# A change to a kernel

A Trainium2 kernel in raw Bass. Each change is traced through the code before it is run; then its result is given, and at the end why.

## The inputs

From the reference program:

~~~python
D_MODEL = 1024
BATCH = 1
SEQ = 512
DEPTH = 1
CHUNK = 64
N_META = 16
Q_BLOCK = 128
HEAD_DIM = 64
ROPE_DIM = HEAD_DIM // 4
ROPE_THETA = 500000.0
SB_HEADS = 8
DSA_HEADS = 8
KV_LATENT = 128
NOPE_DIM = HEAD_DIM - ROPE_DIM
IDX_HEADS = 8
IDX_DIM = 64
TOPK_MAX = 256
N_GROUPS = 4
EXP_PER_GROUP = 8
N_EXPERTS = N_GROUPS * EXP_PER_GROUP
TOP_E = 2
D_EXPERT = 512
EXPERT_BLOCK = 128
NORM_EPS = 1e-6
SB_W = SB_HEADS * HEAD_DIM
DSA_W = DSA_HEADS * HEAD_DIM
SPLITS = (SB_W, SB_W, SB_W, DSA_W, KV_LATENT, ROPE_DIM, IDX_HEADS * IDX_DIM, IDX_DIM, IDX_HEADS, D_MODEL, D_MODEL)
IN_WIDTH = 3 * SB_W + DSA_W + KV_LATENT + ROPE_DIM + IDX_HEADS * IDX_DIM + IDX_DIM + IDX_HEADS + 2 * D_MODEL
D_MIX = D_MODEL
CONV_CH = D_MIX // 2
CONV_GROUPS = 8
CONV_K = 3
N_HEADS = 8
N_KV_HEADS = 2
ATTN_WIDTH = N_HEADS * HEAD_DIM
KV_WIDTH = N_KV_HEADS * HEAD_DIM
IN_WIDTH_2 = 3 * CONV_CH + ATTN_WIDTH + 2 * KV_WIDTH
WINDOW = 128
BLOCK = 128
N_BUCKETS = 32
MAX_DISTANCE = 128
def setup_inputs(seed=0):
    out = dict(first_inputs(seed))
    for name, value in second_inputs(seed + 1).items():
        if name != "x":
            out[name + "_2"] = value
    return out
def setup_inputs(seed=0):
    import zlib
    import numpy as np
    out = dict(_drawn_inputs(seed))
    spreads = {}
    factors = {'b_group': 2.943,
     'b_router': 2.982,
     'q_norm_g_2': 4.786,
     'k_norm_g_2': 4.656,
     'sinks_2': 200.0}
    for name, (base, spread) in spreads.items():
        noise = np.random.default_rng([zlib.crc32(name.encode()), seed]).standard_normal(out[name].shape)
        drawn = base * np.exp(spread * noise) if base else spread * noise
        out[name] = jnp.asarray(drawn.astype(out[name].dtype))
    for name, factor in factors.items():
        out[name] = (out[name] * factor).astype(out[name].dtype)
    return out
~~~

## The kernel

This version passes the check below. Parts that the changes do not touch are left out, as marked.

~~~python
import numpy as np
import concourse.bass as bass
from concourse import mybir
from concourse.alu_op_type import AluOpType as ALU
from contextlib import ExitStack
from functools import partial
F32 = mybir.dt.float32
F32R = mybir.dt.float32r
U32 = mybir.dt.uint32
I32 = mybir.dt.int32
F16 = mybir.dt.float16
ACT = mybir.ActivationFunctionType
AX = mybir.AxisListType.X
# ... lines 14 to 20 left out
        self.sem, self.by, self.n, self.at, self.total = sem, by, 0, {}, None
# ... lines 22 to 40 left out
    def then_inc(self, sem, value):
        return self
# ... lines 43 to 47 left out
    def wait_ge(self, sem, value):
        if value > self.seen.get(id(sem), 0):
            self.seen[id(sem)] = value
            if not self.counting:
                self.eng.wait_ge(sem, value)
# ... lines 53 to 93 left out
O_WORK = 47360
# ... lines 95 to 107 left out
        self.ac = counter(name + "_act") if "ac" in has else None
        self.dv = counter(name + "_dve") if "dv" in has else None
        self.po = counter(name + "_pool") if "po" in has else None
# ... lines 111 to 120 left out
def build(nc, A, ctx):
    with nc.sbuf_tensor("arena", [128, ARENA], F32) as AR:
        pass
    PS = ctx.enter_context(nc.psum_tensor("psum", [128, 8, 512], F32))
# ... lines 125 to 131 left out
    def alias(off, words):
        if (off, words) not in names:
            with ExitStack() as before:
                if off:
                    before.enter_context(nc.sbuf_tensor(f"before_{off}_{words}", [128, off], F32))
# ... lines 137 to 141 left out
    def at(off, n):
        return AR[:, off:off + n]
    def at3(off, a, b):
        return AR[:, off:off + a * b].rearrange("p (a b) -> p a b", a=a)
    def short(off, n):
        return AR[:, off:off + n // 2].bitcast(F16)
# ... lines 148 to 152 left out
    CST = at(O_CST, C_N)
# ... lines 154 to 161 left out
    IO = CST[:, C_IOTA:C_IOTA + 128]
# ... lines 163 to 168 left out
    OW = O_WORK
# ... lines 170 to 340 left out
    def split_upper(ac, i):
        raw, there = proj_raw(i)
# ... lines 343 to 346 left out
    def split_lower(dv, i):
        raw, there = proj_raw(i)
# ... lines 349 to 483 left out
    def proj_dv(dv):
        step[0] = 0
# ... lines 486 to 490 left out
        def pair(x):
# ... lines 492 to 584 left out
    S = Stage(counter, "stick", "pe ac dv po")
# ... lines 586 to 693 left out
        ac.activation(e, e, ACT.Exp, scale=-1.0).then_inc(*S.ac())
        ac.wait_ge(*S.ac.now())
        ac.activation(e, e, ACT.Ln, bias=1.0).then_inc(*S.ac(*name))
# ... lines 697 to 720 left out
    step = [0]
    def sums(dv, count):
        for _ in range(count):
# ... lines 724 to 766 left out
        po.affine_select(out=x, in_=x, pattern=[[1, 128]], compare_op=ALU.is_gt, fill=0.0,
                         base=0, channel_multiplier=-1).then_inc(*S.po(*name))
# ... lines 769 to 807 left out
    def sparse_pe(pe):
# ... lines 809 to 826 left out
        def index(n):
            nk, np_, w = keys_of(n)
            for j in range(4):
                for i in range(np_):
                    for x in range(2):
                        p0, b = 64 * x, 2 * x + i
                        claim(b)
                        ins = pe.matmul(PS[:, b, 0:w], QI[p0:p0 + 64, j, 128 * n:128 * n + 128],
                                        (KID if x else KIX)[p0:p0 + 64, i * w:i * w + w], True, True)
                        if i == np_ - 1:
                            ins.then_inc(*D.pe("index", n, 2 * j + x))
                        bank[b] = D.ac["index", n, 2 * j + x]
# ... lines 839 to 889 left out
    def sparse_ac(ac):
# ... lines 891 to 898 left out
        def index(n):
            nk, np_, w = keys_of(n)
            for h in range(8):
                b = 2 * (h % 2)
                if n or h > 1:
                    ac.wait_ge(*(D.dv["score", n, h - 2] if h > 1 else D.dv["score", n - 1, h + 6]))
                ac.wait_ge(*D.pe["index", n, h])
                ac.activation(RS[h % 2][:, 0:nk].rearrange("p (a b) -> p a b", a=np_), PS[:, b:b + np_, 0:w], ACT.Relu).then_inc(
                    *D.ac("index", n, h))
# ... lines 908 to 912 left out
        before = None
        for n in range(4):
            nk, _, _ = keys_of(n)
# ... lines 916 to 945 left out
    def sparse_dv(dv):
        def view(n, x):
            nk, np_, _ = keys_of(n)
# ... lines 949 to 961 left out
        def best(n):
            nk, _, _ = keys_of(n)
# ... lines 964 to 979 left out
        for _ in best(0):
            pass
        before = None
# ... lines 983 to 1049 left out
    def split_up(ac, i):
        raw, there, kk = up_raw(i)
# ... lines 1052 to 1055 left out
    def split_rest(dv, i):
        raw, there, kk = up_raw(i)
# ... lines 1058 to 1326 left out
        def own():
            dv.wait_ge(*R.dv.now())
# ... lines 1329 to 1453 left out
        po.indirect_dma_start(out=XR[g % 2], out_offset=None, in_=xu,
                              in_offset=bass.IndirectOffsetOnAxis(ap=XI[:, g:g + 1].bitcast(U32), axis=0),
                              bounds_check=T - 1, oob_is_err=False).then_inc(*d_x[g % 2]("x", g))
    def store_y(po, s, x, inc):
        po.indirect_dma_start(out=yb, out_offset=bass.IndirectOffsetOnAxis(ap=YI[:, s:s + 1].bitcast(U32), axis=0),
                              in_=YS[x], in_offset=None, bounds_check=4 * T + 127, oob_is_err=False).then_inc(*inc)
# ... lines 1460 to 1472 left out
    def place(i, kk):
# ... lines 1474 to 1735 left out
    def combine_ac(ac):
        def first(n):
# ... lines 1738 to 1758 left out
    X = XT[:, :, META:TK]
# ... lines 1760 to 1813 left out
        def own():
            dv.wait_ge(*FN.dv.now())
# ... lines 1816 to 1843 left out
        def own():
            dv.wait_ge(*FN.dv.now())
# ... lines 1846 to 1891 left out
    def splits_ac(ac):
        made = [0]
        def ahead(j):
            while made[0] < min(j, 26):
                i = made[0]
                made[0] += 1
                raw, there = mix_raw(i)
# ... lines 1899 to 1903 left out
    def splits_dv(dv):
        made = [0]
        def ahead(j):
            while made[0] < min(j, 26):
                i = made[0]
                made[0] += 1
                raw, there = mix_raw(i)
# ... lines 1911 to 1920 left out
    def mix_pe(pe):
        final_pe(pe)
        before = [None] * 8
# ... lines 1924 to 1926 left out
        def product(j, b, ks, rows, there):
# ... lines 1928 to 1977 left out
        def turned(n):
            kc0, _ = width(n)
# ... lines 1980 to 1990 left out
        def values(n):
            kc0, _ = width(n)
# ... lines 1993 to 2041 left out
        def there(k):
# ... lines 2043 to 2049 left out
        before[3] = F.dv["score", 3]
# ... lines 2051 to 2058 left out
        before[0], before[1], before[2], before[6] = F.dv["mean", 3], F.dv["normed", 3], F.dv["normed", 3], F.ac["y square", 3]
# ... lines 2060 to 2077 left out
    def mix_ac(ac):
# ... lines 2079 to 2094 left out
        def exponentials(n):
            kc0, _ = width(n)
# ... lines 2097 to 2102 left out
        def turned(n):
            kc0, _ = width(n)
# ... lines 2105 to 2172 left out
    def mix_dv(dv):
        ahead = splits_dv(dv)
        def own():
            dv.wait_ge(*F.dv.now())
# ... lines 2177 to 2195 left out
        def score(n):
# ... lines 2197 to 2206 left out
            dv.tensor_reduce(ST[:, 0:8], sc, AX, ALU.max, negate=True).then_inc(*F.dv())
# ... lines 2208 to 2211 left out
        def turned(n):
            kc0, _ = width(n)
# ... lines 2214 to 2239 left out
        def split(r):
            for y in range(2):
                v = parts(YZ[y], 2)[:, :, :, 128 * r:128 * r + 128]
                dv.wait_ge(*F.ac["y split", r, y])
                dv.tensor_tensor(v[:, 1], YT2[:, 2 * y:2 * y + 2, 128 * r:128 * r + 128], v[:, 0].bitcast(F32),
                                 ALU.subtract).then_inc(*(F.dv("y split", r) if y else F.dv()))
        def conv_split(i):
            v = parts(HCR[i], 2)
            dv.wait_ge(*F.ac["conv split", i])
            dv.tensor_tensor(v[:, 1], YC[:, 2 * i:2 * i + 2, :], v[:, 0].bitcast(F32), ALU.subtract).then_inc(
# ... lines 2250 to 2301 left out
    N3, K = Stage(counter, "norm3", "pe ac dv"), Stage(counter, "keys", "pe ac dv")
    d_keys, d_xs, d_hl, d_hrest, d_xl = (dma_counter(x) for x in ("keys", "xs", "hl", "hrest", "xl"))
    H2 = at3(OW, 8, T)
    KEYS = at3(O_TEMP + 1536, 16, 128)
    xs = nc.dram_tensor("xs", [128, 8, 512], F32, kind="Internal").ap()
    hs = nc.dram_tensor("hs", [128, 8, 512], F32, kind="Internal").ap()
    DT, SMALL_T = 320, 64
# ... lines 2309 to 2314 stand in the diff
    OG = [O_TEMP, 0]
    assert o <= 2 * O_TEMP
# ... lines 2317 to 2332 stand in the diff
    SF3 = TI[:, 0:2].rearrange("p n h k -> p (n h k)").rearrange("p (h k) -> p h k", h=16)
    EQ3 = [x.rearrange("p (h k i) -> p h k i", h=4, k=16) for x in (at(O_IT, 1024), at(O_IT + 1536 + 1024 + 128 + 512, 1024))]
    NUM3 = PI[2].rearrange("p h k -> p (h k)")
# ... lines 2336 to 2345 left out
    NUM2 = at(OW + 4096, 128)
    NUMF = at(OW + 4352, 128)
    PX2 = at(OW + 4224, 128)
    EQS = [short(x, 2048).rearrange("p (s g a t) -> p s g a t", s=2, g=4, t=2) for x in (OW, OW + 2048, O_IT)]
# ... lines 2350 to 2360 stand in the diff
    FH = [alias(O_TEMP + 9216 + 1024 * k, 1024) for k in range(5)] + [alias(O_EQ + 1024 * k, 1024) for k in range(3)]
    WQH = [alias(O_TEMP, 1024), alias(O_EQ + 3072, 1024)]
    o = O_TEMP + 9216 + 5 * 1024
# ... lines 2364 to 2367 left out
    FP = [at(RING + 2048 + DT * i, DT) for i in range(6)] + [at(DT * i, DT) for i in range(2)]
    es = nc.dram_tensor("es", [128, 8 * DT], F32, kind="Internal").ap()
    FIRST_IN = ((0,), (1, 2), (3, 4), (5, 6), (7,))
    FIRST_SPLIT = {4: 0, 6: 1, 7: 2, 10: 3, 11: 4, 13: 5, 14: 6}
    d_fu = [dma_counter(f"first{i}") for i in range(5)]
# ... lines 2373 to 2382 left out
    def norm3_sums(pe, i):
        pe.wait_ge(*N3.ac["square", i])
        for n in range(4):
            first = i == 0 and n == 0
            ins = pe.matmul(PS[:, 3, 0:4] if first else PS[:, 3, n:n + 1], SQ8[i][:, 128 * n:128 * n + 128],
                            CST[:, C_SEL + 127:C_SEL + 131] if first else NEG[:, 0:1], first, i == 7 and n == 3)
# ... lines 2389 to 2392 left out
    def keys_sp(sp):
# ... lines 2394 to 2399 left out
        for x, those in enumerate(FIRST_IN):
            if x:
                sp.wait_ge(*K.pe["q", x - 1, 3])
# ... lines 2403 to 2405 left out
        wait_all(sp, K)
        sp.wait_ge(*d_xs["hs"])
        sp.wait_ge(*Y.ac["out", 5])
        sp.dma_start(out=es[:, 0:6 * DT], in_=at(RING + 2048, 6 * DT)).then_inc(*d_es())
        sp.wait_ge(*Y.ac["out", 7])
        sp.dma_start(out=es[:, 6 * DT:8 * DT], in_=at(0, 2 * DT)).then_inc(*d_es())
    def keys_pe(pe):
        def scores(c):
            i, f = c // 4, c % 4
            pe.wait_ge(*K.ac["q", i, f])
            if i:
                pe.wait_ge(*K.ac["s", c - 4])
            if c == 0:
                pe.wait_ge(*d_keys.end())
            for n in range(4):
                ins = pe.matmul(PS[:, 4 + f, 128 * n:128 * n + 128], QP[i % 2][:, f, 128 * n:128 * n + 128],
                                KEYS[:, c, :], True, True)
            ins.then_inc(*K.pe("s", c))
        pe.wait_ge(*N3.dv["scale"])
        over_rows(pe, 4, RR[:, 0:4]).then_inc(*N3.pe("scale"))
        for c in range(16):
            i, f = c // 4, c % 4
            if i:
                pe.wait_ge(*K.ac["q", i - 1, f])
            w = [x[:, :].rearrange("p (k b) -> p k b", k=8) for x in (WQH[c % 2], query_lower(c))]
            pe.wait_ge(*Y.ac["wq", c])
            for k in range(8):
                pe.wait_ge(*Y.ac["rows", k])
                pe.matmul(PS[:, f, :], w[0][:, k, :], query_rows(k)[:, 0, :], k == 0, False)
            pe.wait_ge(*Y.po["wq", c])
            for k in range(8):
                pe.matmul(PS[:, f, :], w[1][:, k, :], query_rows(k)[:, 0, :], False, False)
            for k in range(8):
                pe.wait_ge(*K.dv["rows", k])
                ins = pe.matmul(PS[:, f, :], w[0][:, k, :], query_rows(k)[:, 1, :], False, k == 7)
            ins.then_inc(*K.pe("q", i, f))
# ... lines 2442 to 2444 left out
        for u in range(8):
            pe.wait_ge(*Y.po["lower", u])
            if u > 2:
                pe.wait_ge(*Y.ac["out", u - 3])
            else:
                pe.wait_ge(*K.ac["q", 3, u])
            w = [x[u][:, :].rearrange("p (k b) -> p k b", k=8) for x in (FUH, FUL)]
            for k in range(8):
                hv = query_rows(k)[:, :, 0:DT]
                for i, (x, y) in enumerate(THREE):
                    ins = pe.matmul(PS[:, u % 3, 0:DT], w[x][:, k, :], hv[:, y, :], k == 0 and i == 0, k == 7 and i == 2)
            ins.then_inc(*Y.pe("product", u))
        wait_all(pe, K)
        pe.wait_ge(*d_xs["hs"])
    def out_first(ac, u):
        ac.wait_ge(*Y.pe["product", u])
        ac.activation(FP[u], PS[:, u % 3, 0:DT], ACT.Copy).then_inc(*Y.ac("out", u))
    def keys_ac(ac):
        def scores(c):
            if c > 1:
                ac.wait_ge(*K.dv["best", c - 2])
            ac.wait_ge(*K.pe["s", c])
            ac.activation(SS[c % 2], PS[:, 4 + c % 4, :].rearrange("p (a b) -> p a b", a=4), ACT.Copy).then_inc(*K.ac("s", c))
        def first_split(u):
            ac.wait_ge(*first_there(u))
            ac.activation(FUH[u][:, :], at(FU[u] + 1024, 1024), ACT.Copy).then_inc(*Y.ac("upper", u))
# ... lines 2471 to 2513 left out
    def keys_dv(dv):
        def own():
            dv.wait_ge(*K.dv.now())
# ... lines 2517 to 2520 left out
        def pairs(h):
            return [(CU[:, n, :], CV[:, n, :], TV[:, n, h, :], TI[:, n, h, :]) for n in range(4)]
        def top16(items, *name):
            own()
            for src, _, v, _ in items:
                dv.max(v[:, 0:8], src).then_inc(*K.dv())
            own()
            for src, _, v, x in items:
                dv.max_index(x[:, 0:8].bitcast(U32), v[:, 0:8], src).then_inc(*K.dv())
            for src, tmp, v, _ in items:
                dv.match_replace(tmp, v[:, 0:8], src, -3.0e38).then_inc(*K.dv())
            own()
            for _, tmp, v, _ in items:
                dv.max(v[:, 8:16], tmp).then_inc(*K.dv())
            own()
            for k, (_, tmp, v, x) in enumerate(items):
                dv.max_index(x[:, 8:16].bitcast(U32), v[:, 8:16], tmp).then_inc(
                    *(K.dv(*name) if k == len(items) - 1 else K.dv()))
# ... lines 2539 to 2546 left out
        for k in range(8):
            dv.wait_ge(*Y.ac["rows", k])
            dv.scalar_tensor_tensor(query_rows(k)[:, 1], H2[:, k, :], MOD[:, 24 + k:25 + k], query_rows(k)[:, 0].bitcast(F32),
                                    ALU.add, ALU.subtract).then_inc(*K.dv("rows", k))
        for c in range(16):
            dv.wait_ge(*K.ac["s", c])
# ... lines 2553 to 2555 left out
            if c > 2 and c % 2:
                dv.wait_ge(*Y.po["sums", c // 2 - 1])
                cands = pairs(c // 2 - 1)
            mine = [(SS[c % 2][:, n, :], TM[:, n, :], SV[:, n, c, :], SI[:, n, c, :]) for n in range(4)]
            top16(mine + cands, "best", c)
        top16(sums(7), "best", 16)
        own()
        dv.tensor_copy(SF, SI.bitcast(U32)).then_inc(*K.dv("index"))
        wait_all(dv, K)
    def keys_po(po):
        def query_rest(c):
            po.wait_ge(*Y.ac["wq", c])
            po.tensor_tensor(query_lower(c)[:, :], query_raw(c), WQH[c % 2][:, :].bitcast(F32), ALU.subtract).then_inc(
                *Y.po("wq", c))
        def first_rest(u):
            po.wait_ge(*Y.ac["upper", u])
            po.tensor_tensor(FUL[u][:, :], at(FU[u] + 1024, 1024), FUH[u][:, :].bitcast(F32), ALU.subtract).then_inc(
                *Y.po("lower", u))
        def sums(h):
            po.wait_ge(*K.dv["best", 2 * h + 1])
            pair_sums(po, h, lambda last: Y.po("sums", h) if last else Y.po())
# ... lines 2577 to 2587 left out
        wait_all(po, K)
        po.wait_ge(*d_xs["hs"])
    G = Stage(counter, "gather", "pe ac dv po")
    d_gd = [[dma_counter(f"gd{i}{j}") for j in range(4)] for i in range(2)]
    d_small = dma_counter("small")
    d_first = dma_counter("first")
    SPL = [alias(2048 * i, 2048) for i in range(5)]
    FB = 10240 + 2048
    GG_W = 2 * DT + SMALL_T
    assert FB + 8 * DT <= FB + 3072 == 15360
# ... lines 2598 to 2600 left out
    H2R = at3(o, 8, DT)
    GSL = [o + 4 * DT * i for i in range(2)]; o += 8 * DT
# ... lines 2603 to 2608 left out
    HSR = [alias(o + 4 * DT * i, 4 * DT) for i in range(4)]; o += 16 * DT
# ... lines 2610 to 2615 left out
    o = OW
    GE = [at(o + DT * i, DT) for i in range(3)]; o += 3 * DT
# ... lines 2618 to 2620 left out
    ROWS_OF = [at(x, 1024) for x in [o, o + 1024] + rows]
    H2S = at3(o, 8, 512 - DT)
    assert o + 2048 <= 52624
    LEAD = 2
    QUADS_OF = (32, 32, 16)
    FIRST = (0, 32, 64, 80)
# ... lines 2627 to 2633 stand in the diff
    def tile_of(q4):
        return min(q4 // 32, 2)
    def g_of(m):
        w = 4 * QUADS_OF[m]
        return AR[:, OG[m % 2]:OG[m % 2] + 128 * w].rearrange("p (a t r) -> p a t r", a=32, r=4)
# ... lines 2639 to 2644 stand in the diff
        there = PS[:, 6, 256:512] if n == 1 else PS[:, 7, 0:256]
        return there.bitcast(F16).rearrange("p (s t) -> p s t", s=4)
    def of_oct(o8):
        m = tile_of(2 * o8)
# ... lines 2649 to 2662 stand in the diff
                ins = pe.transpose(turned16(n)[:, s, :], (IAB16 + WHL)[s], ID16)
# ... lines 2664 to 2669 stand in the diff
            for x4 in range(QUADS_OF[m]):
                q4 = FIRST[m] + x4
                o8, b = q4 // 2, q4 % 6
                i = o8 % NB
# ... lines 2674 to 2677 left out
                    pe.wait_ge(*G.ac["g", q4 - 6])
                for x in range(4):
                    t = 4 * (q4 % 2) + x
                    for part in (UPW, LOW):
# ... lines 2682 to 2690 stand in the diff
            if n == 2:
                ac.wait_ge(*G.dv["pxs"])
                ac.activation(PXS, PXS, ACT.Exp).then_inc(*G.ac("pxs"))
        def weighted(o8):
# ... lines 2695 to 2697 left out
            for x in range(2):
                ac.activation(UPW[i][:, 3, :, x], EQS[i][:, 0, 3, :, x], ACT.Copy, scale=WSC[:, 0, o8, x:x + 1]).then_inc(
                    *(G.ac("hot", o8) if x and not low else G.ac()))
            for x in range(low):
# ... lines 2702 to 2711 stand in the diff
            for x4 in range(QUADS_OF[m]):
                q4 = FIRST[m] + x4
                if q4 % 2 == 0 and q4 // 2 + LEAD < OCTS:
                    weighted(q4 // 2 + LEAD)
# ... lines 2716 to 2721 left out
                ac.activation(g_of(m)[:, :, 4 * x4:4 * x4 + 4, :], PS[:, q4 % 6, :].rearrange("p (x a r) -> p a x r", x=4, r=4),
                              ACT.Copy, scale=1.0 / ONE16).then_inc(*G.ac("g", q4))
                if q4 == EARLY_SPLIT:
                    split_act(ac, 0)
# ... lines 2726 to 2781 stand in the diff
            own()
            dv.reciprocal(SMX, SMX).then_inc(*G.dv())
            yield
            own()
            dv.tensor_tensor(PX, PX, SMX.unsqueeze(2).to_broadcast([128, 8, 16]), ALU.mult).then_inc(*G.dv())
            yield
            flat = PX.rearrange("p h k -> p (h k)")
            own()
            dv.tensor_scalar(WHL[0], flat, ONE16, None, ALU.mult).then_inc(*G.dv())
# ... lines 2791 to 2819 stand in the diff
            yield
            dv.wait_ge(*G.pe["turn", n])
            t0, w = 128 * n, 4 * QUADS_OF[n]
            if n == 2:
                dv.tensor_copy(IDXT.bitcast(U32), PS[:, 7, 448:512]).then_inc(*G.dv())
# ... lines 2825 to 2831 stand in the diff
            dv.wait_ge(*G.dv["it", m])
            if o8 >= NB:
                dv.wait_ge(*G.pe["g", 2 * (o8 - NB) + 1])
            for s in range(2):
                dv.tensor_tensor(EQS[i][:, s], IO2.rearrange("p (a t) -> p a t", t=2).unsqueeze(1).to_broadcast([128, 4, 128, 2]),
                                 there[:, s].unsqueeze(2).to_broadcast([128, 4, 128, 2]), ALU.is_equal).then_inc(
                    *(G.dv("eq8", o8) if s else G.dv("first8", o8)))
# ... lines 2839 to 2848 stand in the diff
        equal(0)
        equal(1)
        weighted(0)
        for m in range(3):
            for x4 in range(QUADS_OF[m]):
# ... lines 2854 to 2859 left out
                n, step = chosen_in(q4)
                if step == 0:
                    following = choice(n)
                next(following, None)
                if q4 == ROWS_AT:
                    dv.wait_ge(*d_hl["h"])
                    for y in range(4):
                        hv = hs_parts(y)
                        dv.wait_ge(*G.ac["h", y])
# ... lines 2869 to 2886 stand in the diff
            for x4 in range(QUADS_OF[m]):
                q4 = FIRST[m] + x4
                if q4 % 2 == 0 and q4 // 2 + LEAD < OCTS:
# ... lines 2890 to 2896 stand in the diff
    AHEAD = 3
    UNITS = dense_units()
    LOOP, TAIL = UNITS[:-3], (125, 126, 127)
# ... lines 2900 to 2910 left out
    ROWS_IN_TURN = []
# ... lines 2912 to 2918 left out
    def unit(kind, x):
        return UNITS.index((kind, x))
# ... lines 2921 to 2925 left out
    def g_piece(sp, p):
        sp.dma_start(out=at(GSL[p % 2], 4 * DT), in_=gd[:, p].rearrange("p t r -> p (t r)")).then_inc(*ring[3 + p % 2]("g", p))
    def g_slice(x):
        return at(GSL[(x // 4) % 2], 4 * DT).rearrange("p (t r) -> p t r", r=4)[:, :, x % 4]
    TURNED_ROWS = [at(O_TEMP + 2048 + 1024 * i, 1024) for i in range(3)]
    def dense_sp(sp):
        def write(m, q, t0=0, n=None):
            n = 4 * QUADS_OF[m] if n is None else n
            a0 = 2 if m == 2 and q == 0 else 8 * q
            last = t0 + n == 4 * QUADS_OF[m]
            sp.dma_start(out=gd[:, a0:8 * q + 8, 128 * m + t0:128 * m + t0 + n, :], in_=g_of(m)[:, a0:8 * q + 8, t0:t0 + n, :]).then_inc(
# ... lines 2937 to 2942 left out
        sp.dma_start(out=H2R, in_=hs[:, :, 0:DT]).then_inc(*d_hl("h"))
# ... lines 2944 to 2960 left out
        sp.dma_start(out=at(FB, 8 * DT), in_=es).then_inc(*d_first())
# ... lines 2962 to 2967 left out
        sp.dma_start(out=H2S, in_=hs[:, :, DT:512]).then_inc(*d_hrest("rest"))
# ... lines 2969 to 2995 left out
        sp.dma_start(out=out[:, :, DT:T], in_=X[:, :, DT:T]).then_inc(*d_out())
        for n in (0, 2, 1):
            t0, t1 = 128 * n, min(128 * n + 128, DT)
            for h in range(2):
                sp.wait_ge(*E.dv["x", n, 4 * h + 3])
                sp.dma_start(out=out[:, 4 * h:4 * h + 4, t0:t1], in_=X[:, 4 * h:4 * h + 4, t0:t1]).then_inc(*d_out())
# ... lines 3002 to 3006 left out
    def dense_po(po):
# ... lines 3008 to 3010 left out
        for i, (kind, k, c) in enumerate(ROWS_IN_TURN):
# ... lines 3012 to 3018 left out
            if i >= len(ROWS_OF):
                was, before, _ = ROWS_IN_TURN[i - len(ROWS_OF)]
# ... lines 3021 to 3144 left out
    def dense_ac(ac):
        def split(j):
            split_act(ac, j)
        def product(x):
# ... lines 3149 to 3161 left out
        product(2)
        product(3)
        upper(1, gated(1))
        for x in range(4, 8):
            product(x)
            if x < 6:
                upper(x - 2, gated(x - 2))
        for j, (kind, x) in enumerate(UNITS):
# ... lines 3170 to 3177 left out
            if kind == "u":
# ... lines 3179 to 3182 left out
                ac.activation(e, PS[:, 7, 0:DT], ACT.Gelu_apprx_tanh).then_inc(*E.ac("gelu", x))
# ... lines 3184 to 3197 left out
    def dense_dv(dv):
        def split(j):
# ... lines 3200 to 3203 left out
            dv.tensor_tensor(s[:, 1024:2048], at(RAW[(j // 2) % 3] + 1024 * (j % 2), 1024), s[:, 0:1024].bitcast(F32),
                             ALU.subtract).then_inc(*E.dv("split", j))
# ... lines 3206 to 3210 left out
        def product(x):
            e, p = at(FB + DT * x, DT), x // 4
            dv.wait_ge(*E.ac["gelu", x])
            dv.tensor_tensor(e[:, 256:DT], e[:, 256:DT], g_of(2)[:, p, :, x % 4], ALU.mult).then_inc(*E.dv())
            dv.wait_ge(*ring[3 + p]["g", p])
            dv.tensor_tensor(e[:, 0:256], e[:, 0:256], at3(G_FIRST[p], 256, 4)[:, :, x % 4], ALU.mult).then_inc(*E.dv("weighted", x))
        def lower(x, e):
            gg = gg_of(x)
            dv.wait_ge(*E.ac["gg", x])
            dv.tensor_tensor(gg[:, 1, :], e, gg[:, 0, :].bitcast(F32), ALU.subtract).then_inc(*E.dv("gg", x))
        def choice():
            def own():
                dv.wait_ge(*E.dv.now())
            ti = TI[:, 3].bitcast(U32)
            weights = PXS.rearrange("p (h k) -> p h k", h=8)
            io16 = IO[:, 0:16].unsqueeze(1).unsqueeze(1).to_broadcast([128, 4, 16, 16])
            dv.tensor_scalar(PI[3].bitcast(U32), ti, 3, None, ALU.logical_shift_right).then_inc(*E.dv())
            dv.tensor_scalar(PI[1].bitcast(U32), ti, 2, None, ALU.logical_shift_right).then_inc(*E.dv())
            yield
            own()
            dv.tensor_copy(PI[0], PI[3].bitcast(U32)).then_inc(*E.dv())
            dv.tensor_copy(PI[1], PI[1].bitcast(U32)).then_inc(*E.dv())
            dv.tensor_copy(PI[2], ti).then_inc(*E.dv())
            yield
            own()
            dv.tensor_scalar(PI[0], PI[0], -1.0, 0.0, ALU.add, ALU.max).then_inc(*E.dv())
            own()
            dv.scalar_tensor_tensor(PI[0], PI[1], -6.0, PI[0], ALU.add, ALU.max).then_inc(*E.dv())
            yield
            own()
            dv.scalar_tensor_tensor(PI[0], PI[2], -48.0, PI[0], ALU.add, ALU.max).then_inc(*E.dv())
            own()
            dv.tensor_scalar(PI[1], PI[0], 8.0, 8.0, ALU.mult, ALU.add).then_inc(*E.dv())
            dv.tensor_scalar(PI[3], PI[0], 4.0, 24.0, ALU.mult, ALU.add).then_inc(*E.dv())
            yield
            own()
            dv.scalar_tensor_tensor(PI[1], PI[0], 16.0, PI[1], ALU.mult, ALU.min).then_inc(*E.dv())
            own()
            dv.scalar_tensor_tensor(PI[3], PI[0], 48.0, PI[3], ALU.add, ALU.min).then_inc(*E.dv())
            yield
            own()
            dv.tensor_tensor(PI[1], PI[1], PI[3], ALU.min).then_inc(*E.dv())
            own()
            dv.tensor_tensor(PI[1], PI[2], PI[1], ALU.subtract).then_inc(*E.dv())
            yield
            dv.tensor_reduce(SMX, weights, AX, ALU.add).then_inc(*E.dv())
# ... lines 3257 to 3259 left out
            dv.tensor_tensor(weights, weights, SMX.unsqueeze(2).to_broadcast([128, 8, 16]), ALU.mult).then_inc(*E.dv())
            yield
            for i, (s, h) in enumerate(PARTS):
                eq = EQ3[i % 2]
                own()
                dv.tensor_tensor(eq, io16, PI[s][:, h:h + 4].unsqueeze(3).to_broadcast([128, 4, 16, 16]),
# ... lines 3266 to 3272 stand in the diff
                yield
            own()
            dv.scalar_tensor_tensor(NUM3, IAB[0], 128.0, IAB[1], ALU.mult, ALU.add).then_inc(*E.dv())
            own()
            dv.tensor_copy(IDX.bitcast(U32), NUM3).then_inc(*E.dv("idx", 3))
            yield
        split(0)
        wait_all(dv, G)
        product(0)
        split(1)
        product(1)
        lower(0, at(FB, DT))
        product(2)
        lower(1, at(FB + DT, DT))
        split(2)
        product(3)
        for x in range(4, 8):
            if x < 6:
                lower(x - 2, at(FB + DT * (x - 2), DT))
            product(x)
        third = choice()
        for j, (kind, x) in enumerate(UNITS):
# ... lines 3295 to 3298 left out
            if j == 0:
                dv.wait_ge(*d_hrest["rest"])
                dv.tensor_copy(H2T2.rearrange("p (k c t) -> p k c t", k=8, c=2),
                               H2S[:, :, 0:FEW].unsqueeze(2).to_broadcast([128, 8, 2, FEW])).then_inc(*E.dv("twice"))
# ... lines 3303 to 3308 left out
            for k in FEW_DOTS.get(j, []):
                row, there = rows_of("few dot", k, 0)
                dv.wait_ge(*E.ac["few rows"])
                dv.wait_ge(*there)
                dv.tensor_tensor_reduce(row, row, H2T2, 1.0, 0.0, ALU.mult, ALU.add, Z2[:, k:k + 1]).then_inc(*E.dv("few dot", k))
            for k in DOTS.get(j, []):
                row, there = rows_of("dot", k, 0)
                dv.wait_ge(*E.ac["rows"])
                dv.wait_ge(*there)
                dv.tensor_tensor_reduce(row, row, H2T, 1.0, 0.0, ALU.mult, ALU.add, ZS[:, k:k + 1]).then_inc(*E.dv("dot", k))
            for k in SUMS.get(j, []):
                row, there = rows_of("sum", k, 0)
                dv.wait_ge(*there)
# ... lines 3322 to 3338 left out
            if j + 2 in ROUND:
# ... lines 3340 to 3343 left out
                dv.scalar_tensor_tensor(W32[r % 4], IO[:, 0:32].unsqueeze(1).to_broadcast([128, 2, 32]), float(r),
                                        WT.rearrange("p (c j) -> p c j", c=2)[:, :, r:r + 1].to_broadcast([128, 2, 32]),
                                        ALU.is_equal, ALU.mult).then_inc(*E.dv("w32", r))
            if j in FOLD:
# ... lines 3348 to 3350 left out
                for k in range(8):
                    c = 128 * (k % 4)
                    src = PS[:, 6, c + 64 * (k // 4):c + 64 * (k // 4) + 64] if few else PS[:, 6 + k // 4, c:c + 128]
                    dst = X[:, k, DT:DT + FEW] if few else X[:, k, DT + FEW:T]
# ... lines 3355 to 3359 left out
        def folded(n):
            dv.wait_ge(*E.pe["turned", n])
            for k in range(8):
                if n == 2:
                    src, dst = PS[:, 4, 64 * k:64 * k + 64], X[:, k, 256:DT]
# ... lines 3365 to 3502 left out
~~~

## The check

Each version is built for the chip and then run in the instruction-level simulator with its race detector on. The run must end, and the outputs must be finite and agree with the reference within bounds. A version can fail by a data race, a semaphore race, a deadlock, NaN or inf, wrong values, a read of memory that it has not written, or a refusal by the build. The simulator fills memory that was never written with NaN and refuses most reads of bytes that still belong to an earlier tile. The race detector takes semaphore waits and drains, with what follows from them, as order. Queue order serves between TensorE's matmuls and transposes, except in the row-tile case below; on another engine it does not order a compute instruction's write after an earlier compute instruction's read, whatever the distance. It also counts as data races, when nothing orders them, two engines on one PSUM bank and 32-partition quadrant, reads included; two matmuls from different row tiles of one tiling mode into one bank and quadrant; and two Pool instructions in which different Q7 cores both read or both write the same 16 partitions, the cores being counted from each operand's start partition. A wait on an engine's compute instruction covers its earlier compute instructions. Most reads of SBUF or PSUM bytes last written under another tensor's name are refused, padding included.

## Change 1, to the kernel above

~~~diff
--- before.py
+++ after.py
@@ -2309,6 +2309,7 @@
     gd = nc.dram_tensor("gd", [128, 32, DT, 4], F32, kind="Internal").ap()
     o = O_TEMP + 1536
     o += 2048
+    O_QP = o
     QP = [at3(o + 2048 * i, 4, T) for i in range(2)]; o += 4096
     SS = [at3(o + 512 * i, 4, 128) for i in range(2)]; o += 1024
     TM = at3(o, 4, 128); o += 512
@@ -2317,16 +2318,18 @@
     o = 2 * O_TEMP
     SV = at(o, 1024).rearrange("p (n h k) -> p n h k", n=4, h=16); o += 1024
     SI = at(o, 1024).rearrange("p (n h k) -> p n h k", n=4, h=16); o += 1024
-    SF = at(o, 1024).rearrange("p (n h k) -> p n h k", n=4, h=16); o += 1024
+    SF = short(o, 1024).rearrange("p (n h k) -> p n h k", n=4, h=16); o += 1024
     CU, CV = at3(o, 4, 64), at3(o + 256, 4, 64); o += 512
     O_EQ = o
-    EQ = [at(o + 2048 * i, 2048).rearrange("p (h k i) -> p h k i", h=8, k=16) for i in range(2)]; o += 4096
-    EQ_FIRST = [q.rearrange("p a b -> p (a b)").rearrange("p (h k i) -> p h k i", h=8, k=16) for q in QP]
+    o += 4096
+    OWN, EQ = ([[short(x + y + 1024 * i, 2048).rearrange("p (i a) -> p i a", i=16) for i in range(2)] for x in (O_QP, O_EQ)]
+               for y in (0, 2048))
     O_IT = o
     o += 1536
     TV, TI = (at(o + 512 * i, 512).rearrange("p (n h k) -> p n h k", n=4, h=8) for i in range(2)); o += 1024
     PX = at3(o, 8, 16); o += 128
-    PI = [at3(o + 128 * i, 8, 16) for i in range(4)]; o += 512
+    PI = [at3(o + 128 * i, 8, 16) for i in range(4)]
+    PH = [short(o + x, 128) for x in (0, 64, 256, 320)]; o += 512
     O_NA = o; o += 1024
     O_IAB = o
     IAB = [at(o + 128 * i, 128) for i in range(2)]; o += 256
@@ -2350,11 +2353,12 @@
     UPW, LOW = ([short(x + 512 * y, 1024).rearrange("p (g a t) -> p g a t", g=4, t=2) for x, y in places]
                 for places in (((OW + 1024, 0), (OW + 3072, 0), (O_IT + 1024, 0)), ((OW + 1024, 1), (OW + 3072, 1), (O_NA, 0))))
     IO2 = short(O_NA + 512, 256)
-    IAB16 = [short(OW + 4864 + 64 * i, 128) for i in range(2)]
-    WHL = [short(OW + 4992 + 64 * i, 128) for i in range(2)]
+    IAB16 = [short(OW + 5024 + 64 * i, 128) for i in range(2)]
+    WHL = [short(O_IAB + 64 * i, 128) for i in range(2)]
+    IOR = short(O_IAB + 128, 128).rearrange("p (i a) -> p i a", i=16)
     WSC = at(OW + 4480, 160).rearrange("p (s o x) -> p s o x", s=2, x=2)
-    LOWS = short(OW + 4640, DT)
-    ID16 = short(OW + 4800, 128)
+    PARTS16 = short(OW + 4640, 2 * DT).rearrange("p (s t) -> p s t", s=2)
+    ID16 = short(OW + 4960, 128)
     ONE16 = 32768.0
     WQ = (0, 2, 3, 1)
     Y = Stage(counter, "first products", "pe ac po")
@@ -2627,7 +2631,7 @@
     QUADS = 80
     CHOICE = {1: 0, 2: 32}
     EARLY_SPLIT = QUADS - 4
-    EXPS, PICK, TURN, ROWS_AT = 0, (9, 10, 11, 12), 20, 75
+    EXPS, PICK, OWN_AT, SUM, TURN, ROWS_AT = 0, (9, 10, 11, 12), 4, 16, 18, 75
     def chosen_in(q4):
         n = max(n for n in CHOICE if CHOICE[n] <= q4)
         return n, q4 - CHOICE[n]
@@ -2639,6 +2643,8 @@
     def hs_parts(y):
         return HSR[y][:, :].rearrange("p (s k t) -> p s k t", s=2, k=2)
     OCTS = QUADS // 2
+    def codes_of(n):
+        return PS[:, 6, 128:384] if n == 1 else PS[:, 7, 0:256]
     def low_by_scalar(o8):
         return 2 if o8 % 2 else 0
     def turned16(n):
@@ -2649,14 +2655,23 @@
         t0 = 8 * o8 - 128 * m
         return m, turned16(m)[:, :, t0:t0 + 8].rearrange("p s (g t) -> p s g t", g=4)
     PARTS = ((0, 0), (0, 4), (1, 0), (1, 4))
-    def own_indices(n, s, h):
-        v = (SF[:, n] if n < 3 else SF3).rearrange("p (h s) k -> p h s k", s=2)
+    IPARTS = ((0, 0), (0, 8), (1, 0), (1, 8))
+    def own_indices(s, h):
+        v = SF3.rearrange("p (h s) k -> p h s k", s=2)
         return v[:, h:h + 4, s, :].unsqueeze(2).to_broadcast([128, 4, 16, 16])
     def gather_pe(pe):
+        def codes(n):
+            pe.wait_ge(*G.ac["identity"])
+            for s in range(2):
+                for i in range(16):
+                    pe.wait_ge(*(G.po if n else G.dv)["own", n, s, i - i % 8])
+                    ins = pe.matmul(codes_of(n)[:, 128 * s:128 * s + 128], ID16, EQ[n > 0][s][:, i, :], i == 0, i == 15)
+            ins.then_inc(*G.pe("codes", n))
         def turn(n):
-            pe.wait_ge(*(G.dv["codes", n] if n < 2 else G.dv["number", n]))
+            pe.wait_ge(*G.ac["codes", n])
             pe.wait_ge(*G.dv["split", n])
-            pe.wait_ge(*G.ac["identity"])
+            if n == 2:
+                pe.wait_ge(*G.dv["number", n])
             if n:
                 pe.wait_ge(*G.dv["it", n - 1])
             for s in range(4):
@@ -2664,6 +2679,7 @@
             if n == 2:
                 ins = pe.transpose(PS[:, 7, 384:512], NUMF, IDENT)
             ins.then_inc(*G.pe("turn", n))
+        codes(0)
         turn(0)
         pe.wait_ge(*Y.ac["out", 7])
         for m in range(3):
@@ -2682,9 +2698,23 @@
                         ins = pe.matmul(PS[:, b, 128 * x:128 * x + 128], EQS[i][:, 1, t // 2, :, t % 2], part[i][:, t // 2, :, t % 2], part is UPW, part is LOW)
                 ins.then_inc(*G.pe("g", q4))
                 n, step = chosen_in(q4)
+                if step == SUM:
+                    codes(n)
                 if step == TURN:
                     turn(n)
     def gather_ac(ac):
+        def own(n):
+            if n:
+                ac.wait_ge(*Y.pe["product", 7])
+            if n == 2:
+                ac.wait_ge(*G.po["own", 1, 1, 8])
+            for s, i in IPARTS:
+                ac.activation(OWN[n > 0][s][:, i:i + 8].rearrange("p i (h k) -> p i h k", h=8),
+                              SF[:, n].rearrange("p (h s) i -> p s i h", s=2)[:, s, i:i + 8].unsqueeze(3).to_broadcast([128, 8, 8, 16]),
+                              ACT.Copy).then_inc(*G.ac("own", n, s, i))
+        def codes(n):
+            ac.wait_ge(*G.pe["codes", n])
+            ac.activation(short(OW + 5024, 256), codes_of(n), ACT.Copy).then_inc(*G.ac("codes", n))
         def exps(n):
             ac.wait_ge(*G.dv["px", n])
             ac.activation(PX, PX, ACT.Exp).then_inc(*G.ac("px", n))
@@ -2702,10 +2732,16 @@
                 ac.activation(LOW[i][:, 3, :, x], EQS[i][:, 0, 3, :, x], ACT.Copy, scale=WSC[:, 1, o8, x:x + 1]).then_inc(
                     *(G.ac("hot", o8) if x else G.ac()))
         ac.activation(IO2.rearrange("p (a t) -> p a t", t=2), IO.unsqueeze(2).to_broadcast([128, 128, 2]), ACT.Copy).then_inc(*G.ac())
+        ac.activation(IOR, IO[:, 0:16].unsqueeze(2).to_broadcast([128, 16, 8]), ACT.Copy).then_inc(*G.ac())
         ac.activation(ID16, IDENT, ACT.Copy).then_inc(*G.ac("identity"))
+        out_first(ac, 4)
+        out_first(ac, 5)
+        ac.wait_ge(*K.dv["index"])
+        own(0)
+        out_first(ac, 6)
+        out_first(ac, 7)
         exps(0)
-        for u in range(4, 8):
-            out_first(ac, u)
+        codes(0)
         for o8 in range(LEAD):
             weighted(o8)
         for m in range(3):
@@ -2726,56 +2762,78 @@
                 n, step = chosen_in(q4)
                 if step == EXPS:
                     exps(n)
+                if step == OWN_AT:
+                    own(n)
+                if step == SUM + 1:
+                    codes(n)
                 if q4 == ROWS_AT:
                     ac.wait_ge(*d_hl["h"])
                     ac.wait_ge(*G.dv["number", 2])
                     for y in range(4):
                         ac.activation(hs_parts(y)[:, 0], H2R[:, 2 * y:2 * y + 2, :], ACT.Copy).then_inc(*G.ac("h", y))
     def gather_dv(dv):
-        io = PS[:, 6, 0:128]
-        io16 = io[:, 0:16].unsqueeze(1).unsqueeze(1).to_broadcast([128, 4, 16, 16])
+        io = PS[:, 6, 0:16]
         def own():
             dv.wait_ge(*G.dv.now())
+        def pairs(n):
+            for s, i in IPARTS:
+                eq, mine = EQ[n > 0][s][:, i:i + 8, :], OWN[n > 0][s][:, i:i + 8, :]
+                own()
+                dv.wait_ge(*G.ac["identity"])
+                if n:
+                    dv.tensor_tensor(eq, PH[s].unsqueeze(1).to_broadcast([128, 8, 128]), io[:, i:i + 8].unsqueeze(2).to_broadcast([128, 8, 128]),
+                                     ALU.is_equal).then_inc(*G.dv("eq", n, s, i))
+                    yield
+                else:
+                    dv.tensor_tensor(eq.rearrange("p i (b a) -> p i b a", a=8),
+                                     PH[s].rearrange("p (b a) -> p b a", a=8).unsqueeze(1).to_broadcast([128, 8, 16, 8]),
+                                     IOR[:, i:i + 8].unsqueeze(2).to_broadcast([128, 8, 16, 8]), ALU.is_equal).then_inc(*G.dv())
+                    dv.wait_ge(*G.ac["own", n, s, i])
+                    own()
+                    dv.tensor_tensor(eq, eq, mine, ALU.mult).then_inc(*G.dv("own", n, s, i))
         def choice(n):
             if n == 2:
                 own()
                 dv.tensor_tensor(PXS.rearrange("p (h k) -> p h k", h=8), TV[:, 3], TV[:, 3, :, 0:1].to_broadcast([128, 8, 16]),
                                  ALU.subtract).then_inc(*G.dv("pxs"))
                 dv.tensor_copy(SF3, SF[:, 3]).then_inc(*G.dv())
-            ti = TI[:, n].bitcast(U32)
-            eq = EQ if n else EQ_FIRST
+            ti = TI[:, n].rearrange("p h k -> p (h k)").bitcast(U32)
+            eighths, quarters = (PI[k].rearrange("p h k -> p (h k)").bitcast(U32) for k in (3, 1))
+            first, second, place, bound = PH
             own()
             dv.tensor_tensor(PX, TV[:, n], TV[:, n, :, 0:1].to_broadcast([128, 8, 16]), ALU.subtract).then_inc(*G.dv("px", n))
             own()
-            dv.tensor_scalar(PI[3].bitcast(U32), ti, 3, None, ALU.logical_shift_right).then_inc(*G.dv())
-            dv.tensor_scalar(PI[1].bitcast(U32), ti, 2, None, ALU.logical_shift_right).then_inc(*G.dv())
+            dv.tensor_scalar(eighths, ti, 3, None, ALU.logical_shift_right).then_inc(*G.dv())
+            dv.tensor_scalar(quarters, ti, 2, None, ALU.logical_shift_right).then_inc(*G.dv())
             yield
             own()
-            dv.tensor_copy(PI[0], PI[3].bitcast(U32)).then_inc(*G.dv())
-            dv.tensor_copy(PI[1], PI[1].bitcast(U32)).then_inc(*G.dv())
-            dv.tensor_copy(PI[2], ti).then_inc(*G.dv())
+            dv.tensor_copy(first, eighths).then_inc(*G.dv())
+            dv.tensor_copy(second, quarters).then_inc(*G.dv())
+            dv.tensor_copy(place, ti).then_inc(*G.dv())
             yield
             own()
-            dv.tensor_scalar(PI[0], PI[0], -1.0, 0.0, ALU.add, ALU.max).then_inc(*G.dv())
-            own()
-            dv.scalar_tensor_tensor(PI[0], PI[1], -6.0, PI[0], ALU.add, ALU.max).then_inc(*G.dv())
+            dv.tensor_scalar(first, first, -1.0, 0.0, ALU.add, ALU.max).then_inc(*G.dv())
+            own()
+            dv.scalar_tensor_tensor(first, second, -6.0, first, ALU.add, ALU.max).then_inc(*G.dv())
             yield
             own()
-            dv.scalar_tensor_tensor(PI[0], PI[2], -48.0, PI[0], ALU.add, ALU.max).then_inc(*G.dv())
-            own()
-            dv.tensor_scalar(PI[1], PI[0], 8.0, 8.0, ALU.mult, ALU.add).then_inc(*G.dv())
-            dv.tensor_scalar(PI[3], PI[0], 4.0, 24.0, ALU.mult, ALU.add).then_inc(*G.dv())
+            dv.scalar_tensor_tensor(first, place, -48.0, first, ALU.add, ALU.max).then_inc(*G.dv())
+            own()
+            dv.tensor_scalar(second, first, 8.0, 8.0, ALU.mult, ALU.add).then_inc(*G.dv())
+            dv.tensor_scalar(bound, first, 4.0, 24.0, ALU.mult, ALU.add).then_inc(*G.dv())
             yield
             own()
-            dv.scalar_tensor_tensor(PI[1], PI[0], 16.0, PI[1], ALU.mult, ALU.min).then_inc(*G.dv())
-            own()
-            dv.scalar_tensor_tensor(PI[3], PI[0], 48.0, PI[3], ALU.add, ALU.min).then_inc(*G.dv())
+            dv.scalar_tensor_tensor(second, first, 16.0, second, ALU.mult, ALU.min).then_inc(*G.dv())
+            own()
+            dv.scalar_tensor_tensor(bound, first, 48.0, bound, ALU.add, ALU.min).then_inc(*G.dv())
             yield
             own()
-            dv.tensor_tensor(PI[1], PI[1], PI[3], ALU.min).then_inc(*G.dv())
-            own()
-            dv.tensor_tensor(PI[1], PI[2], PI[1], ALU.subtract).then_inc(*G.dv())
+            dv.tensor_tensor(second, second, bound, ALU.min).then_inc(*G.dv())
+            own()
+            dv.tensor_tensor(second, place, second, ALU.subtract).then_inc(*G.dv())
             yield
+            if n == 0:
+                yield from pairs(n)
             dv.wait_ge(*G.ac["px", n])
             own()
             dv.tensor_reduce(SMX, PX, AX, ALU.add).then_inc(*G.dv())
@@ -2791,29 +2849,13 @@
             own()
             dv.scalar_tensor_tensor(WHL[1], flat, ONE16, WHL[0], ALU.mult, ALU.subtract).then_inc(*G.dv("split", n))
             yield
-            for s, h in PARTS:
-                own()
-                dv.tensor_tensor(eq[s][:, h:h + 4], io16, PI[s][:, h:h + 4].unsqueeze(3).to_broadcast([128, 4, 16, 16]),
-                                 ALU.is_equal).then_inc(*G.dv("eq", n, s, h))
-                yield
             if n:
-                yield
-                yield
-            for s, h in PARTS:
-                if n or s or h:
-                    dv.wait_ge(*G.po["eq", n, s, h])
-                else:
-                    own()
-                    dv.tensor_tensor(eq[s][:, h:h + 4], eq[s][:, h:h + 4], own_indices(n, s, h), ALU.mult).then_inc(*G.dv())
-                own()
-                dv.tensor_reduce(IAB[s].rearrange("p (h k) -> p h k", h=8)[:, h:h + 4], eq[s][:, h:h + 4], AX, ALU.add).then_inc(
-                    *G.dv("pair", n, s, h))
-                yield
-            own()
-            dv.tensor_copy(short(OW + 4864, 256), at(O_IAB, 256)).then_inc(*G.dv("codes", n))
+                yield from pairs(n)
+                for _ in range(5):
+                    yield
             if n == 2:
-                own()
-                dv.scalar_tensor_tensor(NUMF, IAB[0], 128.0, IAB[1], ALU.mult, ALU.add).then_inc(*G.dv("number", n))
+                dv.wait_ge(*G.ac["codes", n])
+                dv.scalar_tensor_tensor(NUMF, IAB16[0], 128.0, IAB16[1], ALU.mult, ALU.add).then_inc(*G.dv("number", n))
                 own()
                 dv.tensor_copy(NUM2.bitcast(U32), NUMF).then_inc(*G.dv("idx", n))
                 dv.tensor_copy(PX2, PX.rearrange("p h k -> p (h k)")).then_inc(*G.dv("px2"))
@@ -2825,7 +2867,7 @@
             o0 = t0 // 8
             dv.tensor_copy(WSC[:, :, o0:o0 + w // 8, :], turned16(n)[:, 2:4, 0:w].rearrange("p s (o x) -> p s o x", x=8)[:, :, :, 6:8]).then_inc(
                 *G.dv())
-            dv.tensor_copy(LOWS[:, t0:t0 + w], turned16(n)[:, 3, 0:w]).then_inc(*G.dv("it", n))
+            dv.tensor_copy(PARTS16[:, :, t0:t0 + w], turned16(n)[:, 2:4, 0:w]).then_inc(*G.dv("it", n))
             yield
         def equal(o8):
             i, (m, there) = o8 % NB, of_oct(o8)
@@ -2839,10 +2881,10 @@
         def weighted(o8):
             i, (m, there) = o8 % NB, of_oct(o8)
             dv.wait_ge(*G.dv["first8", o8])
-            dv.tensor_tensor(UPW[i][:, 0:3], EQS[i][:, 0, 0:3], there[:, 2, 0:3].unsqueeze(2).to_broadcast([128, 3, 128, 2]),
+            dv.tensor_tensor(UPW[i][:, 1:3], EQS[i][:, 0, 1:3], there[:, 2, 1:3].unsqueeze(2).to_broadcast([128, 2, 128, 2]),
                              ALU.mult).then_inc(*G.dv("hot", o8))
         dv.wait_ge(*K.ac["s", 14])
-        dv.tensor_copy(io, IO).then_inc(*G.dv())
+        dv.tensor_copy(io, IO[:, 0:16]).then_inc(*G.dv())
         for _ in choice(0):
             pass
         dv.wait_ge(*G.ac["identity"])
@@ -2869,18 +2911,19 @@
                         dv.tensor_tensor(hv[:, 1], H2R[:, 2 * y:2 * y + 2, :], hv[:, 0].bitcast(F32), ALU.subtract).then_inc(
                             *G.dv("h", y))
     def gather_po(po):
-        def pick(n, s, h):
-            po.wait_ge(*G.dv["eq", n, s, h])
-            eq = EQ if n else EQ_FIRST
-            po.tensor_tensor(eq[s][:, h:h + 4], eq[s][:, h:h + 4], own_indices(n, s, h), ALU.mult).then_inc(*G.po("eq", n, s, h))
+        def pick(n, s, i):
+            po.wait_ge(*G.dv["eq", n, s, i])
+            po.wait_ge(*G.ac["own", n, s, i])
+            eq = EQ[n > 0][s][:, i:i + 8, :]
+            po.tensor_tensor(eq, eq, OWN[n > 0][s][:, i:i + 8, :], ALU.mult).then_inc(*G.po("own", n, s, i))
         def weighted(o8):
             i, w = o8 % NB, 4 - low_by_scalar(o8) // 2
             po.wait_ge(*G.dv["first8", o8])
             po.tensor_tensor(LOW[i][:, 0:w], EQS[i][:, 0, 0:w],
-                             LOWS[:, 8 * o8:8 * o8 + 2 * w].rearrange("p (g t) -> p g t", t=2).unsqueeze(2).to_broadcast([128, w, 128, 2]),
+                             PARTS16[:, 1, 8 * o8:8 * o8 + 2 * w].rearrange("p (g t) -> p g t", t=2).unsqueeze(2).to_broadcast([128, w, 128, 2]),
+                             ALU.mult).then_inc(*G.po())
+            po.tensor_tensor(UPW[i][:, 0], EQS[i][:, 0, 0], PARTS16[:, 0, 8 * o8:8 * o8 + 2].unsqueeze(1).to_broadcast([128, 128, 2]),
                              ALU.mult).then_inc(*G.po("hot", o8))
-        for s, h in PARTS[1:]:
-            pick(0, s, h)
         for o8 in range(LEAD):
             weighted(o8)
         for m in range(3):
@@ -2890,7 +2933,7 @@
                     weighted(q4 // 2 + LEAD)
                 n, step = chosen_in(q4)
                 if step in PICK:
-                    pick(n, *PARTS[PICK.index(step)])
+                    pick(n, *IPARTS[PICK.index(step)])
     E = Stage(counter, "dense", "pe ac dv")
     d_out = dma_counter("out")
     d_rows = [dma_counter(f"rows{i}") for i in range(len(ROWS_OF))]
@@ -3266,7 +3309,7 @@
                                  ALU.is_equal).then_inc(*E.dv())
                 yield
                 own()
-                dv.tensor_tensor(eq, eq, own_indices(3, s, h), ALU.mult).then_inc(*E.dv())
+                dv.tensor_tensor(eq, eq, own_indices(s, h), ALU.mult).then_inc(*E.dv())
                 yield
                 own()
                 dv.tensor_reduce(IAB[s].rearrange("p (h k) -> p h k", h=8)[:, h:h + 4], eq, AX, ALU.add).then_inc(*E.dv())
~~~

### Trace

1. The diff in order.
 - Layout: `O_QP` names the QP base. SF becomes f16 through `short(o, 1024)`. `OWN` and `EQ` become f16 [16,128] views: index 0 in QP, index 1 at O_EQ. `PH` puts four f16 [128] views inside PI.
 - Small buffers: `IAB16` goes to OW+5024, `WHL` to O_IAB, `IOR` to O_IAB+128. LOWS becomes `PARTS16` at OW+4640, and ID16 goes to OW+4960.
 - Steps: `OWN_AT` 4, `SUM` 16, `TURN` 18. `codes_of` uses bank 6 columns 128:384 (n=1) or bank 7 columns 0:256.
 - PE: `codes(n)` has 2 x 16 matmuls; `turn` waits on `G.ac["codes", n]`.
 - ACT: `own`, `codes`, IOR, and reordered `out_first`.
 - DVE: `pairs`, the f16 choice, and the end of the reduction. Pool: a new `pick`, and UPW group 0.
 - `dense_dv` drops `n` from `own_indices`.

2. Sizes. `short(off, n)` takes n//2 words. OWN[0] is O_QP + 0 and + 1024, 1024 words each; EQ[0] is O_QP + 2048 and + 3072. Together they fill the 4096 words of QP. With O_EQ the second set fills the 4096 words of the old EQ. The comprehension's outer loop is y in (0, 2048), unpacked to `OWN, EQ`; the inner x gives the index `n > 0`. The lambda-free nesting reads x, y correctly. At function scope O_QP is visible. `[128, 2048]` f16 to `(i a)` with i=16 gives a=128. Closed.

3. Small layout. PARTS16: 2*DT = 640 f16 = 320 words, 4640 to 4960. ID16: 64 words, 4960 to 5024. IAB16: 64 + 64, 5024 to 5152. The former end was 4992 + 128 = 5120. OW = 47360, so the new end is 52512; the passing code asserts `o + 2048 <= 52624` for that region. WSC ends at 4640. WHL: O_IAB to O_IAB+128; IOR 64 words to O_IAB+192, inside the 256 words of IAB. PH at 0, 64 (PI[0]) and 256, 320 (PI[2]); PI[1] and PI[3] stay u32 scratch. None overlap.

4. Who else uses IAB? `dense_dv`'s choice writes IAB[0], IAB[1] in the later stage, after `wait_all(dv, G)`. WHL was last read by turn(2), IOR only in choice(0). NUM3 is PI[2], also written only there. PH is re-formed as PI in dense by fresh writes. Closed.

5. SF f16. `dv.tensor_copy(SF, SI.bitcast(U32))` writes indices 0..127, exact in f16. SF is [4,16,16] = 1024 elements, matching `short(o, 1024)`. SF3 stays f32 at TI[:, 0:2], copied from SF[:, 3] with a cast. `own_indices(s, h)` slices the SF3 [128, 8, 2, 16] view. Good. Does the f16 view carry another tensor's name? `short` slices AR and bitcasts, so the name stays AR.

6. QP reuse. OWN[0] and EQ[0] lie on QP, read by PE score matmuls and written by ACT. DVE's `dv.wait_ge(*K.ac["s", 14])` only precedes the io copy. DVE itself ended keys with top16 c=15, which waited `K.ac["s", 15]`, which follows the PE's last score. ACT executes s 15 in its own queue after waiting `K.pe["s", 15]`. Thus QP reads are over. Is the QP dtype F32 under AR? `at3` is AR as well; the former EQ_FIRST used the same bytes. Closed.

7. O_EQ reuse in own(1). FH and WQH aliases sit on O_EQ to O_EQ+4096. ACT waits `Y.pe["product", 7]` before writing OWN[1], at O_EQ to O_EQ+2048. Aliases are other names; OWN[1] is written whole as AR before pick reads it. EQ[1] is O_EQ+2048 to 4096: FH[7] and WQH[1]. DVE writes it in pairs(1), at step about 8 after choice. DVE's order after product 7: choice(1)'s pairs follow waits on `G.ac["px", 1]`, which ACT increments after `out_first(7)`, itself after product 7. So PE reads are covered. Pool writes FUL through other places, and product 7 waited `Y.po["lower", u]`.

8. `own(2)`: OWN[1] was read by Pool picks of n=1; `po["own",1,1,8]` is the last pick and a wait covers earlier ones. DVE does not touch OWN[1]. EQ[1] rewritten for n=2 by DVE: the last readers were PE codes(1). DVE reached turned(1) by `G.pe["turn", 1]`, after codes(1). Closed.

9. Step counts. choice(n≥1) yields: shifts 1; copies 2; max 3; bounds 4; min 5; place 6; then tail. After that `reduce ... yield` (7, with line(s) left out), `reciprocal` yield, `PX` yield, WHL[0] ... yield, split yield. Visible: the reduce's yield precedes the reciprocal. Pre-change, PICK 9..12 matched the eq slots: the eq for index k at step 9+k or close. In the new order pairs follow split, in the same position. Old tail after eqs: 2 yields, 4 pair yields, 1 yield (codes and number), then turn. New: pairs 4, five yields, then number and its yield. Old: 4 + 2 + 4; new: 4 + 5, so the turn segment comes one step earlier. If eqs fill 10..13 or 9..12, DVE's turn wait sits about step 18 or 19.

10. Deadlock question: PE at step SUM=16 waits on Pool picks at 9..12; those wait on DVE eq at about the same steps and ACT own at step 4. ACT codes at step 17 waits PE's step 16. PE's turn at 18 waits ACT codes at 17 and the split. For n=2, `G.dv["number", 2]` is in the DVE segment about step 18, one before the turn wait. DVE segments counted from the printed yields: 0 to 5 arithmetic, 6 sum and reciprocal, 7 PX, 8 split, 9 to 12 the four eqs, 13 to 17 idle, 18 number, 19 the turn wait. So eqs match `PICK`; PE's `SUM` at 16 needs only picks, ACT's codes at 17 needs only PE, number at 18 needs only ACT, and PE's turn at 18 precedes DVE's 19. This corrects the approximate steps of 7 and 9. No cycle.

11. Start-up order. PE runs `codes(0)` before its wait for `Y.ac["out", 7]`. ACT issues out 4 to 7 and own(0); products 4 to 7 belong to `keys_pe`, and product 7 needs only out 4. `own(0)` waits `K.dv["index"]`, which DVE issues before gather. DVE's pairs(0) needs `own` and not px, so ACT's later exps(0) is free to follow; split 0 then feeds turn(0).

12. PSUM. codes(0) writes bank 7 0:256, whose last reader was s 15, reached through DVE's own. codes(1) writes bank 6 128:384 beside io at 0:16; it waits on all picks, hence all of DVE's io reads. ACT reads at step 17; DVE next touches bank 6 after turn(1), which waits ACT. `first_mm` clears bits, not data, as the Trainium skill's PSUM page states, so io survives for pairs(2), and each s is a complete group before the next. codes(2) in bank 7 replaces turned16(0); tile 0's DVE reads are issued by q4=28, before the eqs at 41 to 44.

13. Values. Each (h,k) has one i equal to PH, so summing 16 slabs through the identity gives SF[h, s, i], at most 127: exact in f16. The intermediate integers (indices under 64, 16*first, 48+first) are exact too. For n=0, IOR repeats i over 8 columns, matching `(b a)`. own(n) lays out i, h, k, and PH is h*16+k: consistent.

14. WAR on IAB16: ACT's codes(n) waits PE codes(n), issued after turn(n-1), and the Trainium skill's TensorE page has matmuls complete in program order. WHL: DVE waited for turn(n-1). NUMF reads IAB16 after the ACT wait, so the dropped `own()` is replaced.

15. Pool. UPW group 0 moves to Pool, DVE keeps 1:3, ACT 3. `po["hot"]` sits on the second instruction and covers both. PE's waits on hot are left out; LOW already depends on Pool. WAR against PE is covered by `first8`, after DVE's `G.pe["g", ...]` wait. Shapes [128,128,2] agree; all operands are SBUF, legal for Pool. PARTS16 is written before `it`, which DVE awaits before `first8`.

16. OG[0] covers QP: ACT's first g write waits on PE g 0, after codes(0) and after DVE's choice(0). The left-out lines could hide a stale use at OW+5120 to 5152; nothing printed shows one.

17. The riskiest new access is codes(1) in bank 6 beside io, closed by `pe.wait_ge(*(G.po if n else G.dv)["own", n, s, i - i % 8])`. No fault was found; the forecast is a pass.

Verdict before the run: it passes the check (chance of passing: 82 in 100).

### Result

The version passed the check. It also gave the right result on a Trainium2 chip.

## Why change 1 passed

A near version failed with a data race:

~~~text
RaceCondition: Single-core race (core 0)
READ(arena) without proper synchronization with prior op WRITE(arena) which is Activation instruction #665, but this READ is only synchronized with Activation instructions through #658.
Prior Instruction I-15448 : ACT Activation out=[dt.float16@arena_set+89600:[[106400, 128], [1, 128]]] in=[dt.float32@arena_set+46328:[[53200, 128], [1, 16], [0, 8]], 0, 1, 0] func=ActivationFunctionType.Copy  update:S[gather_act]++1
[cut]
~~~

From that version to this one:

~~~diff
--- before.py
+++ after.py
@@ -2780,4 +2780,5 @@
                 eq, mine = EQ[n > 0][s][:, i:i + 8, :], OWN[n > 0][s][:, i:i + 8, :]
                 own()
+                dv.wait_ge(*G.ac["identity"])
                 if n:
                     dv.tensor_tensor(eq, PH[s].unsqueeze(1).to_broadcast([128, 8, 128]), io[:, i:i + 8].unsqueeze(2).to_broadcast([128, 8, 128]),
~~~

The weak place is `IOR`, which this change adds. ACT fills it with `ac.activation(IOR, ...)`, and DVE first reads it in the `n == 0` branch of `pairs`, inside the `ALU.is_equal` operation.

There, `own()` waits only on DVE's own counter. `dv.wait_ge(*G.ac["own", n, s, i])` comes after the comparison, and `choice(0)` reaches `dv.wait_ge(*G.ac["px", n])` only after all of `pairs(0)`. The older `dv.wait_ge(*G.ac["identity"])` follows `choice(0)`. What orders the read is `dv.wait_ge(*G.ac["identity"])` inside `pairs`: "identity" is counted on the `ID16` copy, which ACT issues directly after `IOR`. By the check's stated rule, a wait on an engine's compute instruction covers its earlier compute instructions.

The near version lacks exactly that line. Its message names an ACT Copy writing 128 f16 elements from a float32 input with pattern `[1, 16], [0, 8]`, which is the `IOR` fill. It says the read was synchronized with ACT through #658 only, while the write is #665. The reading instruction is cut off; it is likely the `is_equal` of `pairs(0)`.

The trace in hindsight. The outcome was right, but its reasons missed the main risk. Step 3 checked where `IOR` lies and step 4 when it is last read; no step asked what orders ACT's fill before DVE's first read. Step 17 named codes(1) as the riskiest access instead.

The wait that step 17 quotes does not close that access, and step 12's "it waits on all picks" does not hold for its first matmuls. `codes(1)` waits part by part, so its first matmul follows only the pick for s=0, i=0, while DVE still has `io` reads in bank 6 for the later parts. The pass shows that something else orders those reads, likely the waits of PE's quads before `codes(1)`, which are left out.

Step 6, "ended keys with top16 c=15": `top16(sums(7), "best", 16)` follows. Step 9, "the reduce's yield precedes the reciprocal": no yield stands between them, nor between `WHL[0]` and the split, as step 10's segments show. Step 11, "product 7 needs only out 4": it also waits `Y.po["lower", 7]`. Step 11, "needs `own` and not px", omits the identity wait.

Steps 15 and 16 left hot waits and stale uses to unprinted lines; step 12's q4=28 also rests on them. The pass shows no fault there in the simulator, and the chip result was right.

To carry over. When a change adds a small constant table filled by one engine and read by another, find the reader's wait that covers the fill before the first read; waits placed after that read, or on the reader's own counter, do not cover it.
